# A change to a kernel

A Trainium2 kernel in raw Bass. Each change is traced through the code before it is run; then its result is given, and at the end why.

## The inputs

From the reference program:

~~~python
D_MODEL = 1024
BATCH = 1
SEQ = 256
DEPTH = 2
HEAD_DIM = 64
N_MIX_HEADS = D_MODEL // HEAD_DIM
A_Q_HEADS = N_MIX_HEADS // 2
A_KV_HEADS = 2
B_Q_HEADS = N_MIX_HEADS - A_Q_HEADS
B_KV_HEADS = 2
MIX_WIDTH = (A_Q_HEADS + B_Q_HEADS) * HEAD_DIM
QA_W = A_Q_HEADS * HEAD_DIM
KVA_W = A_KV_HEADS * HEAD_DIM
QB_W = B_Q_HEADS * HEAD_DIM
KVB_W = B_KV_HEADS * HEAD_DIM
IN_WIDTH = QA_W + 2 * KVA_W + QB_W + 2 * KVB_W
SPLITS = [QA_W, QA_W + KVA_W, QA_W + 2 * KVA_W, QA_W + 2 * KVA_W + QB_W,
          QA_W + 2 * KVA_W + QB_W + KVB_W]
BLOCK = 128
WINDOW = 128
GRID_W = 64
ROPE_THETA = 10000.0
ROPE_FREQS = HEAD_DIM // 4
PEER_HEADS = 8
PEER_NKEYS = 128
PEER_EXPERTS = PEER_NKEYS * PEER_NKEYS
PEER_DKEY = 256
PEER_TOPK = 16
PEER_CHUNK = 128
DEEPNORM_ALPHA = (2.0 * DEPTH) ** 0.25
DEEPNORM_BETA = (8.0 * DEPTH) ** -0.25
LN_EPS = 1e-5
RMS_EPS = 1e-6
NEG_INF = -1e30
DEPTH_2 = 1
CTX_LEN = 256
H_RET = 4
RET_DK = 128
RET_DV = 128
RET_W = H_RET * RET_DV
H_GDN = 4
def setup_inputs(seed=0):
    out = dict(first_inputs(seed))
    for name, value in second_inputs(seed + 1).items():
        if name != "x":
            out[name + "_2"] = value
    return out
def setup_inputs(seed=0):
    import zlib
    import numpy as np
    out = dict(_drawn_inputs(seed))
    spreads = {}
    factors = {'qn_g': 5.567,
     'kn_g': 4.302,
     'sink': 8.0,
     'gn_a_g': 3.649,
     'gn_b_g': 3.804,
     'norm_mix_post_2': 4.389,
     'norm_ffn_post_2': 6.248,
     'ret_gn_w_2': 5.081,
     'gdn_norm_w_2': 3.755}
    for name, (base, spread) in spreads.items():
        noise = np.random.default_rng([zlib.crc32(name.encode()), seed]).standard_normal(out[name].shape)
        drawn = base * np.exp(spread * noise) if base else spread * noise
        out[name] = jnp.asarray(drawn.astype(out[name].dtype))
    for name, factor in factors.items():
        out[name] = (out[name] * factor).astype(out[name].dtype)
    return out
~~~

## The kernel

This version passes the check below. Parts that the changes do not touch are left out, as marked.

~~~python
import concourse.bass as bass
from concourse import mybir
from contextlib import ExitStack
from itertools import chain
P = 128
ALU = mybir.AluOpType
ACT = mybir.ActivationFunctionType
F32 = mybir.dt.float32
U32 = mybir.dt.uint32
AX = mybir.AxisListType.X
T, D, NC_ = 256, 1024, 2
LAYERS = 2
# ... lines 13 to 34 left out
        self.e, self.sem, self.at, self.n, self.seen = e, sem, at, 0, {}
    def wait_ge(self, sem, value):
        if value and self.seen.get(sem.num, 0) < value:
            self.seen[sem.num] = value
            self.e.wait_ge(sem, value)
    def done(self, ins, *names):
        ins.then_inc(self.sem, 1)
        self.n += 1
        self.tell(*names)
    def tell(self, *names):
        for name in names:
            self.at.put(name, self.sem, self.n)
class Vector(Engine):
    def tt(self, o, a, b, op, *names, chain=True):
        if chain:
            self.wait_ge(self.sem, self.n)
        self.done(self.e.tensor_tensor(o, a, b, op), *names)
    def ts(self, o, a, s1, s2, op0, op1, *names, chain=True):
        if chain:
            self.wait_ge(self.sem, self.n)
        if op1 is None:
            self.done(self.e.tensor_scalar(o, a, s1, None, op0), *names)
        else:
            self.done(self.e.tensor_scalar(o, a, s1, s2, op0, op1), *names)
# ... lines 59 to 61 left out
        self.done(self.e.scalar_tensor_tensor(out=o, in0=a, scalar=s, in1=b, op0=op0, op1=op1), *names)
# ... lines 63 to 65 left out
    def cp(self, o, a, *names):
        self.wait_ge(self.sem, self.n)
        self.done(self.e.tensor_copy(o, a), *names)
# ... lines 69 to 76 left out
        self.done(self.e.max(out=o, in_=a), *names)
# ... lines 78 to 83 left out
        self.done(self.e.match_replace(out=o, in_to_replace=m, in_values=a, imm_value=x), *names)
# ... lines 85 to 89 left out
    def cp(self, o, a, *names):
        self.act(o, a, ACT.Copy, *names)
class Gpsimd(Engine):
    def tt(self, o, a, b, op, *names):
        self.wait_ge(self.sem, self.n)
        self.done(self.e.tensor_tensor(o, a, b, op), *names)
# ... lines 96 to 107 left out
    def mm(self, o, lhsT, rhs, start=True, stop=True):
        return self.e.matmul(o, lhsT, rhs, start=start, stop=stop, skip_group_check=True)
# ... lines 110 to 126 left out
def run(*gens):
    for _ in together(*gens):
        pass
# ... lines 130 to 146 left out
def idle(n):
    for _ in range(n):
        yield
class Side:
    def __init__(self, x, ar, o, t, rows, convs, convs2=(), convs3=()):
        def v(name, n, form, **k):
            return ar(o[name], 1024 * n).rearrange(form, **k)
        self.x, self.tag, self.ar, self.t = x, "x" if x else "ctx", ar, t
# ... lines 155 to 162 left out
    def T(self, i, n=1):
# ... lines 164 to 179 left out
LAST_CHUNK = 6
# ... lines 181 to 196 left out
        self.ysh = two(4352, 2048)
# ... lines 198 to 200 left out
        self.hsh = ar(15104, 512)
        self.sums = [two(6400, 2048), two(8448, 2048)]
# ... lines 203 to 205 left out
def build(nc, d, out):
    import numpy as np
    ctx = ExitStack()
    with ctx:
        def sb(name, n, dt=F32):
            return ctx.enter_context(nc.sbuf_tensor(name, [P, n], dt))
        def sem(name):
            return ctx.enter_context(nc.semaphore(name))
        y_dram = out.rearrange("(c p) n -> p c n", p=P)
        s_pe, s_dve, s_act, s_pool, s_sp = (sem(f"{x}_done") for x in ("pe", "dve", "act", "pool", "sp"))
        s_in, s_out = sem("inputs_loaded"), sem("output_stored")
        s_x0, s_cst = [sem(f"x{c}_loaded") for c in range(2)], sem("constants_loaded")
        ring_sems = [sem(f"ring{i}_loaded") for i in range(RING)]
        gath_sems = [sem(f"gather{i}_landed") for i in range(GATHERS)]
        piece_sems = [[sem(f"piece{w}_{i}_loaded") for i in range(PLACES)] for w in range(2)]
# ... lines 221 to 227 stand in the diff
        h_sb = sb("h", 2048)
        hT_sb = sb("hT", 2048)
        ring = sb("ring", RING * 1024)
        arena = sb("arena", ARENA)
# ... lines 232 to 252 left out
        def ar(o, n):
            assert o + n <= ARENA
            return arena[:, o:o + n]
        def R(i, k):
            return ring[:, i * 1024:(i + k) * 1024]
# ... lines 258 to 262 left out
        st = {n: sm(8) for n in ("sum", "ss", "rs")}
        sc8 = {n: sm(8) for n in ("e10", "e20", "e11", "e21", "ea", "css", "crs", "css2", "crs2", "css3", "crs3")}
# ... lines 265 to 268 left out
        modT, cmT = sm(48), sm(16)
# ... lines 270 to 274 left out
        at = Counts()
# ... lines 276 to 279 left out
        hcT = ar(14720, 2048).rearrange("p (k t) -> p k t", k=8)
# ... lines 281 to 302 left out
        def tensor_program(pe):
            def fresh(*name, among=range(8)):
                b, old = pe.bank(*name, among=among)
                if old:
                    pe.wait_ge(*at("out", *old))
                return b
# ... lines 309 to 312 left out
            def turn_pairs(tag, src_of, nk, *ready, among=range(8)):
                n = 0
                for c in range(2):
# ... lines 316 to 322 stand in the diff
                            yield
            def rows_mm(tag, xT, w, n, *ready, nk=8, woff=0, wstride=512, grain=8, among=range(8)):
# ... lines 325 to 533 left out
            def conv_features(s, xT, kinds, lane, among, *ready):
                cvv = s.conv_scratch(lane)[1].rearrange("p (m t) -> p m t", m=4)
                for a, name, area, f0 in kinds:
# ... lines 537 to 551 left out
                    for c in range(2):
# ... lines 553 to 555 left out
# ... lines 556 to 562 stand in the diff
# ... lines 563 to 571 left out
                for cc in range(2):
                    pe.wait_ge(*at("out", s.tag, "Gk", "T", cc, 0))
# ... lines 574 to 644 left out
            def context_rows():
                s = ctx_side
# ... lines 647 to 653 stand in the diff
                yield from gate_columns(s, hcT, OTHERS)
            def context_states():
# ... lines 656 to 660 left out
                return chain(lane(0), lane(1))
# ... lines 662 to 668 stand in the diff
                    chain(idle(4), conv_features(s, hT, s.conv_blocks3, 2, (6, 7), *ready)), idle(4))
                lane_b = R(0, 7)
# ... lines 671 to 677 left out
                def gates():
                    for p in range(GATE_PHASES):
                        for j in gates_at(p):
                            b = fresh("gate", j, among=(7,))
                            pe.wait_ge(*at("loaded", "gate", j))
# ... lines 683 to 688 left out
                run(gdn_lane(0, [s.T(i) for i in range(13)], (0, 1, 2)),
                    gdn_lane(1, [lane_b[:, 512 * i:512 * (i + 1)] for i in range(13)], (3, 4, 5)),
# ... lines 691 to 711 stand in the diff
                    for j in range(4):
                        t = pe.mm(b[:, j * P:(j + 1) * P], scr[:, j * P:(j + 1) * P], ident)
                    pe.done(t, ("ps", tag, "gate", i))
            def moe():
# ... lines 716 to 730 stand in the diff
                    t = pe.mm(b[:, 0:64], C("ones"), m.Mk[:, c, :], c == 0, c == 1)
                pe.done(t, ("ps", "sizes"))
                for c in range(2):
                    b = fresh("rank", c)
# ... lines 735 to 755 stand in the diff
# ... lines 756 to 760 left out
                rest = (1, 2, 3, 4, 5, 6, 7)
                def one_hots(wave, chunk, places, columns, ranks, b):
                    pe.wait_ge(*at("onehot", wave, chunk))
# ... lines 764 to 770 left out
                def slots():
                    for g in range(3):
                        b = fresh("slots", 0, g, among=(0,))
                        by = 3 if g < 2 else 1
                        for k in range(by):
                            chunk = 3 * g + k
                            places = range(4 * (chunk % 2), 4 * (chunk % 2) + 4)
                            one_hots(0, chunk, places, range(k, 4 * by, by), STEPS[12 * g + k:12 * g + 4 * by:by], b)
                            yield
                        pe.tell(("ps", "slots", 0, g))
                        yield
# ... lines 782 to 786 left out
                def experts(wave, more):
                    steps = WAVES[wave]
                    def turn(s):
                        for k0 in (0, 4):
                            b = fresh("xT", wave, s, k0, among=rest)
                            pe.wait_ge(*at("rows", wave, s))
# ... lines 793 to 807 left out
                    def turn_hidden(s):
                        b = fresh("hT", wave, s, among=rest)
                        pe.wait_ge(*at("hidden", wave, s))
# ... lines 811 to 828 left out
                    for s in range(len(steps) + 1):
# ... lines 830 to 834 left out
                        if s >= 1:
                            down(s - 1)
                        if s < len(steps):
# ... lines 838 to 844 stand in the diff
# ... lines 845 to 849 left out
# ... lines 850 to 856 stand in the diff
                    peer(l, chain(modulation(0, 4), context_rows(),
                                  conv_features(ctx_side, hcT, ctx_side.conv_blocks, 0, OTHERS), idle(5),
# ... lines 859 to 862 left out
        def vector_program(v):
            def take(o, *name):
                v.wait_ge(*at("ps", *name))
                v.cp(o, tile_of(*name)[:, :], ("out", *name))
# ... lines 867 to 1158 left out
                v.ts(dec[:, 4:8], rd[:, 4:8], col, None, ALU.mult, None, ("decay",))
# ... lines 1160 to 1168 stand in the diff
            def row_features(s):
                yield from idle(3 * len(s.row_blocks) + (0 if s.x else 2))
# ... lines 1171 to 1319 left out
                v.tt(S, S, tile_of(*g, "S")[:, :], ALU.add, ("out", *g, "S"))
# ... lines 1321 to 1344 left out
                v.tt(S, S, tile_of(*g, "S")[:, :], ALU.add, ("out", *g, "S"))
# ... lines 1346 to 1363 left out
            def second():
# ... lines 1365 to 1385 left out
                def gates():
                    for p in range(GATE_PHASES):
                        yield
                        for j in gates_at(p):
                            if j < 4:
                                x = (rg, gz)[j // 2][:, :, 256 * (j % 2):256 * (j % 2) + 256]
                                v.wait_ge(*at("gate sigmoid", j))
                                v.tt(x, x, tile_of("gate", j)[:, :].rearrange("p (c n) -> p c n", c=2), ALU.mult,
                                     ("out", "gate", j))
# ... lines 1395 to 1397 left out
                yT = ar(3072, 2048).rearrange("p (k t) -> p k t", k=8)
                mg = ar(5120, 2048).rearrange("p (c n) -> p c n", c=2)
                mo = ar(12288, 2048).rearrange("p (c n) -> p c n", c=2)
                nw = R(17, 1)
                def out_norm(kind, c, y, g, o, mean, n):
# ... lines 1403 to 1416 left out
                    v.wait_ge(*at("y rstd", kind, c))
                    v.tt(heads(y, 4), heads(y, 4), bc(r4, 2, P), ALU.mult)
                    v.tt(y, y, g[:, c, :], ALU.mult, ("y", kind, c))
# ... lines 1420 to 1425 stand in the diff
                            g = gt[:, c, r * 1024 + i * 512:r * 1024 + i * 512 + 512]
                            m = mg[:, c, i * 512:(i + 1) * 512]
                            v.wait_ge(*at("ps", "merge", r, i, c))
                            for j in range(2):
                                v.wait_ge(*at("out", "gate", 2 * (2 + 2 * r + i) + j))
                            ps = tile_of("merge", r, i, c)[:, :]
                            if r == 0:
# ... lines 1433 to 1466 stand in the diff
                m = moe_side
                for c in range(2):
                    v.wait_ge(*at("router exp", c))
                    v.ts(m.sg[:, c, :], m.sg[:, c, :], 1.0, None, ALU.add, None)
                    v.recip(m.sg[:, c, :], m.sg[:, c, :])
                    v.wait_ge(*at("loaded", "router bias"))
# ... lines 1473 to 1480 left out
                for c in range(2):
# ... lines 1482 to 1492 left out
# ... lines 1493 to 1501 stand in the diff
# ... lines 1502 to 1528 left out
                def one_hots(chunk, first, by):
                    if chunk > 1:
                        v.wait_ge(*at("used", "onehot", 0, chunk - 2))
# ... lines 1532 to 1539 left out
                    v.cp(m.ST[:, part], tile_of("slots", wave, g)[:, 0:2 * n].rearrange("p (e x) -> p e x", x=2),
                         ("out", "slots", wave, g))
# ... lines 1542 to 1547 left out
                def slots():
                    for g in range(3):
                        one_hots(3 * g, 8 + 8 * g, 2)
                        yield
                        if g < 2:
                            one_hots(3 * g + 1, 32 + 16 * g, 4)
                            yield
                            one_hots(3 * g + 2, 4 * g, 1)
                            yield
                            ig = rows(0, g, 12 * g, 12).rearrange("p (a b) -> p a b", b=3)
                            iy, r = (x.rearrange("p (a b) -> p a b", b=7)
                                     for x in (m.iy[:, 0:28], sr[:, 28 * g:28 * g + 28]))
                            for k, x0, x1 in ((0, 0, 2), (1, 2, 6), (2, 6, 7)):
                                v.tt(iy[:, :, x0:x1], bc(ig[:, :, k], 2, x1 - x0), r[:, :, x0:x1], ALU.add)
                            v.cp(m.add_to[:, 28 * g:28 * g + 28], m.iy[:, 0:28], ("slots", 0, g))
                        else:
                            ig = rows(0, g, 24, 4)
                            v.tt(heads(m.iy[:, 0:8], 4), bc(ig, 2, 2), heads(sr[:, 56:64], 4), ALU.add)
                            v.cp(m.add_to[:, 56:64], m.iy[:, 0:8], ("slots", 0, g))
                        yield
                def slots_again():
                    for k, (rs, first) in enumerate(zip(AGAIN, AGAIN_FROM)):
                        v.wait_ge(*(at("used", "onehot", 1, k - 8) if k > 7 else at("used", "onehot", 0, LAST_CHUNK)))
# ... lines 1571 to 1580 left out
                def experts(wave, more):
# ... lines 1582 to 1597 left out
                    def turn_hidden(s):
# ... lines 1599 to 1601 left out
# ... lines 1602 to 1607 stand in the diff
# ... lines 1608 to 1610 left out
                    for s in range(len(steps) + 1):
# ... lines 1612 to 1616 left out
                        if s >= 1:
                            down(s - 1)
                        if s < len(steps):
# ... lines 1620 to 1628 stand in the diff
# ... lines 1629 to 1637 left out
# ... lines 1638 to 1650 stand in the diff
# ... lines 1651 to 1658 left out
        def scalar_program(a):
            def take(o, *name):
                a.wait_ge(*at("ps", *name))
                a.cp(o, tile_of(*name)[:, :], ("out", *name))
# ... lines 1663 to 1689 left out
            def rms(tag, xn, src, ss, *ready):
                for c in range(2):
                    for r in ready:
                        a.wait_ge(*at(*r, c))
                    a.act(xn[:, c, :], src[:, c, :], ACT.Square, (tag, "sq", c), accum_out=ss[:, c:c + 1])
# ... lines 1695 to 1912 left out
            def second():
# ... lines 1914 to 1935 left out
                def gates():
                    for p in range(GATE_PHASES):
                        yield
                        for j in gates_at(p):
                            a.wait_ge(*at("ps", "gate", j))
                            ps = tile_of("gate", j)[:, :].rearrange("p (c n) -> p c n", c=2)
# ... lines 1942 to 1948 left out
                yT = ar(3072, 2048).rearrange("p (k t) -> p k t", k=8)
                mo = ar(12288, 2048).rearrange("p (c n) -> p c n", c=2)
# ... lines 1951 to 1953 left out
                run(turned(yT[:, 0:4, :], ("yT", 0), 4), turned(yT[:, 4:8, :], ("yT", 1), 4))
                run(turned(hT, ("mgT",), 8))
                for c in range(2):
                    take(mo[:, c, 512:1024], "mo", 1, c)
                add_gated("mix", mo, ar(8192, 2048).rearrange("p (c n) -> p c n", c=2))
                xn2 = ar(16384, 2048).rearrange("p (c n) -> p c n", c=2)
# ... lines 1960 to 1968 stand in the diff
                    a.wait_ge(*at("ps", "router", c))
                    a.act(m.sg[:, c, :], tile_of("router", c)[:, 0:64], ACT.Exp, ("router exp", c), ("out", "router", c),
                          scale=-1.0)
# ... lines 1972 to 1981 stand in the diff
                    steps = WAVES[wave]
                    def turn(s):
# ... lines 1984 to 1986 left out
                        for j in range(4):
                            k = 4 + j
                            a.act(m.XT[s % 2][:, k * P:(k + 1) * P], tile_of("xT", wave, s, 4)[:, j * P:(j + 1) * P],
                                  ACT.Identity, ("out", "xT", wave, s, 4), chain=False,
                                  bias=m.sh2[:, k:k + 1], scale=gs2[:, k:k + 1])
                    def up(s):
                        if s >= 2:
                            a.wait_ge(*at("hidden", wave, s - 2))
                        a.wait_ge(*at("ps", "up", wave, s))
# ... lines 1996 to 2001 stand in the diff
# ... lines 2002 to 2020 left out
# ... lines 2021 to 2029 stand in the diff
# ... lines 2030 to 2036 left out
        def gpsimd_program(g):
            mhalf = C("mhalf")
# ... lines 2039 to 2044 stand in the diff
                for c in range(2):
                    rsqrt(asm[f"rs{c}"], ("rope var", l, c), "rope rstd", l, c)
# ... lines 2047 to 2133 left out
            def context_rows():
# ... lines 2135 to 2141 stand in the diff
                yield from idle(5)
            def context_states():
# ... lines 2144 to 2147 left out
                        yield
# ... lines 2149 to 2155 stand in the diff
                def gdn_lane(dr, TT):
# ... lines 2157 to 2159 left out
                    gdn_lane(1, [lane_b[:, 512 * i:512 * (i + 1)] for i in range(13)]))
# ... lines 2161 to 2180 stand in the diff
                        g.e.indirect_dma_start(out=m.xg[s % 4], out_offset=None, in_=x_tab, in_offset=index(m.row_of, s),
# ... lines 2182 to 2187 stand in the diff
                            i = 2 if wave else n % 2
# ... lines 2189 to 2210 left out
                seen = dict(g.seen)
# ... lines 2212 to 2218 stand in the diff
            for l in range(LAYERS):
# ... lines 2220 to 2226 left out
        def sync_program(sp):
            def load(o, src, sem, *names, after=()):
                for name in after:
                    sp.wait_ge(*at(*name))
                sp.e.dma_start(o, src).then_inc(sem, 16)
                counts[sem.num] = counts.get(sem.num, 0) + 16
                for name in names:
                    at.put(name, sem, counts[sem.num])
            def block(i, k, src, *names, after=(), sems=ring_sems):
                load(R(i, k)[:, 0:src.shape[-1]], src, sems[i], *names, after=after)
            def row(i, r, *names, after=()):
                block(i, 1, d["rows"][r:r + 1, :].to_broadcast([P, D]), *names, after=after)
            def rows_of(x):
                return x.rearrange("(c p) n -> p c n", p=P)
            def modulate(blocks, before):
                for i in blocks:
                    block(16, 4, d["w_mod"][i], ("loaded", "w_mod", i),
                          after=[("used", "w_mod", i - 1) if i > blocks[0] else before])
# ... lines 2245 to 2298 left out
            for j in range(12):
                block(13 + 2 * (j % 2), 2, d["w_gates"][j], ("loaded", "gate", j),
                      after=[("used", "gate", j - 2)] if j > 1 else [("used", "x", "Rv"), ("used", "x", "Rq")])
            block(13, 4, d["w_gdn_out"], ("loaded", "merge", 1), after=[("used", "gate", 10), ("used", "gate", 11)])
# ... lines 2303 to 2309 stand in the diff
            m = moe_side
# ... lines 2311 to 2324 stand in the diff
                    src = d["w_down"][bass.ds(e.pop(rank), 1), :, :] if part == 2 else \
                        d["w_gu"][bass.ds(e[rank], 1), :, 2048 * part:2048 * part + 2048]
                    old = [("used", "piece", wave, *PIECES[wave][n - PLACES][0:2])] if n >= PLACES else before(n)
# ... lines 2328 to 2334 stand in the diff
            over = sp.e.value_load(flag[0:1, 0:1], min_val=0, max_val=1)
            seen = dict(sp.seen)
# ... lines 2337 to 2347 stand in the diff
        vector_program(Vector(stand_in, s_dve, at))
# ... lines 2349 to 2351 left out
        at.known = True
        block = ctx.enter_context(nc.Block())
# ... lines 2354 to 2402 left out
    rows = np.full((P, 64), 1000.0)
# ... lines 2404 to 2409 left out
    at, o = {}, 0
    for k, v in t.items():
        at[k] = (o, v.shape[1])
        o += v.shape[1]
    return at, o, np.ascontiguousarray(np.concatenate([v.astype(f) for v in t.values()], 1))
# ... lines 2415 to 2428 left out
    rows = [a["ln_in_g"], a["ln_in_b"]]
# ... lines 2430 to 2460 left out
    r["w_o2"] = tiles(a["w_o_2"][0])
# ... lines 2462 to 2478 left out
    for name, rows in TABLES.items():
# ... lines 2480 to 2483 left out
~~~

## The check

Each version is built for the chip and then run in the instruction-level simulator with its race detector on. The run must end, and the outputs must be finite and agree with the reference within bounds. A version can fail by a data race, a semaphore race, a deadlock, NaN or inf, wrong values, a read of memory that it has not written, or a refusal by the build. The simulator fills memory that was never written with NaN and refuses most reads of bytes that still belong to an earlier tile.

## Change 1, to the kernel above

~~~diff
--- before.py
+++ after.py
@@ -221,7 +221,7 @@
         s_post = sem("post_loaded")
         xg_sems = [[sem(f"rows{w}_{i}_landed") for i in range(4)] for w in range(2)]
         s_gab, s_ctx = sem("gab_loaded"), sem("context_loaded")
-        s_x, s_tab, s_yin = sem("rows_stored"), sem("sums_zeroed"), sem("sums_loaded")
+        s_x, s_tab, s_yin = sem("rows_stored"), sem("sums_started"), [sem(f"sums{c}_loaded") for c in range(2)]
         s_y = [sem(f"rows_added{w}") for w in range(3)]
         x_tab, y_tab = d["x_tab"], d["y_tab"]
         flag = ctx.enter_context(nc.sbuf_tensor("flag", [P, 1], U32))
@@ -316,7 +316,7 @@
                     for k0 in range(0, nk, 4):
                         b = fresh(*tag, c, k0, among=among)
                         for name in ready:
-                            pe.wait_ge(*at(*name))
+                            pe.wait_ge(*at(*name[:-1], c if name[-1] == "each" else name[-1]))
                         turn4(b, lambda k: src_of(c, k), k0, *tag, c, k0)
                         n += 1
                         if n % 2 == 0:
@@ -556,7 +556,7 @@
                         yield
                     if a != 1:
                         yield from turn_pairs((s.tag, name, "T"), lambda c, k, a=a: s.GG[:, a, c, k * P:(k + 1) * P], 4,
-                                              ("unit", s.tag, name, 0), ("unit", s.tag, name, 1), among=among)
+                                              ("unit", s.tag, name, "each"), among=among)
             def gdn_chunk(s, dr, c, TT, among):
                 tri = C("triF") if dr == 0 else C("triB")
                 GR, Dm, DT, Am, AT, Xm, XT, Pm, U, WT, kk, vn, qe = TT
@@ -647,7 +647,7 @@
                 xn = s.T(0, 4).rearrange("p (c n) -> p c n", c=2)
                 for _ in range(3):
                     yield
-                yield from turn_pairs(("hcT",), lambda c, k: xn[:, c, k * P:(k + 1) * P], 8, ("hc", 0), ("hc", 1),
+                yield from turn_pairs(("hcT",), lambda c, k: xn[:, c, k * P:(k + 1) * P], 8, ("hc", "each"),
                                       among=OTHERS)
                 ready = [("out", "hcT", c, k0) for c in range(2) for k0 in (0, 4)]
                 yield from row_features(s, hcT, OTHERS, *ready)
@@ -662,7 +662,7 @@
             def second():
                 s = x_side
                 xn = s.T(0, 4).rearrange("p (c n) -> p c n", c=2)
-                run(turn_pairs(("hxT",), lambda c, k: xn[:, c, k * P:(k + 1) * P], 8, ("hx", 0), ("hx", 1)))
+                run(turn_pairs(("hxT",), lambda c, k: xn[:, c, k * P:(k + 1) * P], 8, ("hx", "each")))
                 ready = [("out", "hxT", c, k0) for c in range(2) for k0 in (0, 4)]
                 run(row_features(s, hT, (0, 1), *ready), conv_features(s, hT, s.conv_blocks, 0, (2, 3), *ready),
                     conv_features(s, hT, s.conv_blocks2, 1, (4, 5), *ready), gate_columns(s, hT, (6, 7), *ready),
@@ -691,21 +691,21 @@
                     ret_lane(), gates())
                 yT = ar(3072, 2048).rearrange("p (k t) -> p k t", k=8)
                 mg = ar(5120, 2048).rearrange("p (c n) -> p c n", c=2)
-                run(turn_pairs(("yT", 0), lambda c, k: s.Oret[:, c, k * P:(k + 1) * P], 4, ("y", 0, 0), ("y", 0, 1)),
-                    turn_pairs(("yT", 1), lambda c, k: s.Ogdn[:, c, k * P:(k + 1) * P], 4, ("y", 1, 0), ("y", 1, 1)))
+                run(turn_pairs(("yT", 0), lambda c, k: s.Oret[:, c, k * P:(k + 1) * P], 4, ("y", 0, "each")),
+                    turn_pairs(("yT", 1), lambda c, k: s.Ogdn[:, c, k * P:(k + 1) * P], 4, ("y", 1, "each")))
+                gate_rows("mix", ar(8192, 1024))
                 for r, area in ((0, 0), (1, 13)):
                     for i in range(2):
                         run(rows_mm(("merge", r, i), yT[:, r * 4:r * 4 + 4, :], R(area, 4), 512, ("loaded", "merge", r),
                                     ("out", "yT", r, 0, 0), ("out", "yT", r, 1, 0), nk=4, woff=i * 512, wstride=1024))
-                run(turn_pairs(("mgT",), lambda c, k: mg[:, c, k * P:(k + 1) * P], 8, ("mg",)))
+                run(turn_pairs(("mgT",), lambda c, k: mg[:, c, k * P:(k + 1) * P], 8, ("mg", "each")))
                 ready = [("out", "mgT", c, k0) for c in range(2) for k0 in (0, 4)]
                 for i, area in ((1, 0), (0, 7)):
                     run(rows_mm(("mo", i), hT, R(area, 4), 512, ("loaded", "w_o2", i), *ready))
-                add_gated("mix", ar(8192, 1024))
                 xn2 = ar(16384, 2048).rearrange("p (c n) -> p c n", c=2)
-                run(turn_pairs(("h2T",), lambda c, k: xn2[:, c, k * P:(k + 1) * P], 8, ("h2", 0), ("h2", 1)))
+                run(turn_pairs(("h2T",), lambda c, k: xn2[:, c, k * P:(k + 1) * P], 8, ("h2", "each")))
                 moe()
-            def add_gated(tag, scr):
+            def gate_rows(tag, scr):
                 for i in range(2):
                     b = fresh(tag, "gate", i)
                     pe.wait_ge(*at(tag, "gate", i))
@@ -716,15 +716,19 @@
                 m = moe_side
                 ready = [("out", "h2T", c, k0) for c in range(2) for k0 in (0, 4)]
                 run(rows_mm(("router",), hT, R(19, 1), 64, ("loaded", "router"), *ready, wstride=64))
-                for f in range(4):
+                shared = [None, None]
+                def shared_up(f):
                     if f % 2 == 0:
-                        b = fresh("shared", f // 2)
+                        shared[f // 2] = fresh("shared", f // 2)
                         pe.wait_ge(*at("loaded", "w_sh gate"))
+                    b = shared[f // 2]
                     for k in range(8):
                         t = pe.mm(b[:, (f % 2) * 256:(f % 2 + 1) * 256], R(12, 4)[:, k * 512 + f * P:k * 512 + (f + 1) * P],
                                   hT[:, k, :], k == 0, k == 7)
                     if f % 2:
                         pe.done(t, ("ps", "shared", f // 2))
+                shared_up(0)
+                shared_up(1)
                 b = fresh("sizes")
                 for c in range(2):
                     pe.wait_ge(*at("Mk", c))
@@ -735,21 +739,24 @@
                     if c == 1:
                         pe.mm(b[:, 0:64], C("ones"), m.Mk[:, 0, :], True, False)
                     pe.done(pe.mm(b[:, 0:64], C("up"), m.Mk[:, c, :], c == 0, True), ("ps", "rank", c))
+                shared_up(2)
                 for c in range(2):
                     b = fresh("RWT", c)
                     pe.wait_ge(*at("RW", c))
                     pe.done(pe.tr(b[:, 0:P], m.RW[:, c, :], ident), ("ps", "RWT", c))
-                hv = m.hsh.rearrange("p (f t) -> p f t", f=2)
-                pe.wait_ge(*at("hidden", "shared"))
-                pe.wait_ge(*at("loaded", "w_sh"))
-                for c in range(2):
-                    for n in range(2):
-                        b = fresh("ysh", c, n)
-                        for f in range(2):
-                            t = pe.mm(b[:, :], hv[:, f, c * P:(c + 1) * P],
-                                      R(16, 2)[:, f * 1024 + n * 512:f * 1024 + n * 512 + 512], f == 0, f == 1)
-                        pe.done(t, ("ps", "ysh", c, n))
-                pe.tell(("used", "w_sh"))
+                shared_up(3)
+                def shared_down():
+                    hv = m.hsh.rearrange("p (f t) -> p f t", f=2)
+                    pe.wait_ge(*at("hidden", "shared"))
+                    pe.wait_ge(*at("loaded", "w_sh"))
+                    for c in range(2):
+                        for n in range(2):
+                            b = fresh("ysh", c, n, among=rest)
+                            for f in range(2):
+                                t = pe.mm(b[:, :], hv[:, f, c * P:(c + 1) * P],
+                                          R(16, 2)[:, f * 1024 + n * 512:f * 1024 + n * 512 + 512], f == 0, f == 1)
+                            pe.done(t, ("ps", "ysh", c, n))
+                    pe.tell(("used", "w_sh"))
                 by_rank = [fresh("by rank", x) for x in range(2)]
                 pe.wait_ge(*at("permutation"))
                 for c in range(2):
@@ -838,7 +845,9 @@
                             turn_hidden(s)
                 more = slots()
                 advance(more, 4)
+                shared_down()
                 experts(0, more)
+                gate_rows("ffn", ar(2304, 1024))
                 pe.wait_ge(*at("over"))
                 for x in range(2):
                     pe.wait_ge(*at("first wave", x))
@@ -850,7 +859,6 @@
                 with pe.e.Else():
                     pe.e.sem_inc(pe.sem, pe.n - first)
                 pe.seen = seen
-                add_gated("ffn", ar(12544, 1024))
             for l in range(LAYERS):
                 attention(l)
                 if l == 0:
@@ -1160,9 +1168,9 @@
             def rms(tag, xn, src, ss, rs, *ready):
                 for c in range(2):
                     v.wait_ge(*at(tag, "sq", c))
-                v.ts(rs[:, 0:2], ss[:, 0:2], 1.0 / D, 1e-6, ALU.mult, ALU.add, (tag, "var"))
-                v.wait_ge(*at(tag, "rstd"))
-                for c in range(2):
+                    v.ts(rs[:, c:c + 1], ss[:, c:c + 1], 1.0 / D, 1e-6, ALU.mult, ALU.add, (tag, "var", c))
+                for c in range(2):
+                    v.wait_ge(*at(tag, "rstd", c))
                     for r in ready:
                         v.wait_ge(*at(*r))
                     v.ts(xn[:, c, :], src[:, c, :], rs[:, c:c + 1], None, ALU.mult, None, (tag, c))
@@ -1420,6 +1428,8 @@
                 run(out_norm(0, 0, s.Oret[:, 0, :], rg, 0, True, 0), out_norm(0, 1, s.Oret[:, 1, :], rg, 0, True, 1),
                     out_norm(1, 0, s.Ogdn[:, 0, :], gz, 512, False, 2), out_norm(1, 1, s.Ogdn[:, 1, :], gz, 512, False, 3))
                 run(turned(yT[:, 0:4, :], ("yT", 0), 4), turned(yT[:, 4:8, :], ("yT", 1), 4))
+                mix_gate = ar(7168, 1024)
+                gate_rows("mix", modT[:, 16:24], mix_gate, ar(8192, 512), R(18, 1))
                 for r in range(2):
                     for i in range(2):
                         for c in range(2):
@@ -1433,34 +1443,34 @@
                                 v.tt(m, g, ps, ALU.mult, ("out", "merge", r, i, c))
                             else:
                                 v.tt(g, g, ps, ALU.mult, ("out", "merge", r, i, c))
-                                v.tt(m, m, g, ALU.add, ("mg",))
+                                v.tt(m, m, g, ALU.add, ("mg", c))
                 run(turned(hT, ("mgT",), 8))
                 for c in range(2):
                     take(mo[:, c, 0:512], "mo", 0, c)
                 for c in range(2):
                     v.wait_ge(*at("out", "mo", 1, c))
-                add_gated("mix", mo, modT[:, 16:24], ar(7168, 1024), ar(8192, 2048).rearrange("p (c n) -> p c n", c=2),
-                          R(18, 1))
+                add_gated("mix", mo, mix_gate)
                 xn2 = ar(16384, 2048).rearrange("p (c n) -> p c n", c=2)
                 rms("h2", xn2, h, st["ss"], st["rs"])
                 v.wait_ge(*at("gs2"))
                 run(turned_affine(hT, ("h2T",), gs2, modT[:, 24:32]))
                 moe()
-            def add_gated(tag, y, gate, gb, scr, w):
+            def gate_rows(tag, gate, gb, scr, w):
                 for i in range(2):
                     if i:
                         v.wait_ge(*at("ps", tag, "gate", 0))
                     for j in range(4):
                         k = 4 * i + j
-                        v.cp(scr[:, 0, j * P:(j + 1) * P], gate[:, k:k + 1].to_broadcast([P, P]), (tag, "gate", i))
+                        v.cp(scr[:, j * P:(j + 1) * P], gate[:, k:k + 1].to_broadcast([P, P]), (tag, "gate", i))
                     take(gb[:, i * 512:(i + 1) * 512], tag, "gate", i)
                 v.wait_ge(*at("loaded", tag, "post"))
                 v.tt(gb, gb, w, ALU.mult, (tag, "gated"))
+            def add_gated(tag, y, gb):
                 for c in range(2):
                     v.wait_ge(*at(tag, "sq", c))
-                v.ts(st["rs"][:, 0:2], st["ss"][:, 0:2], 1.0 / D, 1e-6, ALU.mult, ALU.add, (tag, "var"))
-                v.wait_ge(*at(tag, "rstd"))
-                for c in range(2):
+                    v.ts(st["rs"][:, c:c + 1], st["ss"][:, c:c + 1], 1.0 / D, 1e-6, ALU.mult, ALU.add, (tag, "var", c))
+                for c in range(2):
+                    v.wait_ge(*at(tag, "rstd", c))
                     v.stt(y[:, c, :], y[:, c, :], st["rs"][:, c:c + 1], gb, ALU.mult, ALU.mult)
                     v.tt(h[:, c, :], h[:, c, :], y[:, c, :], ALU.add, (tag, "h", c))
             def moe():
@@ -1493,9 +1503,6 @@
                     v.max8(m.m8, cb)
                     v.replace8(cb, m.m8, cb, -2e38)
                     v.ts(cb, cb, -1e38, None, ALU.is_lt, None, ("Mk", c))
-                v.wait_ge(*at("out", "shared", 1))
-                v.tt(m.hsh, m.ysh[:, 0, 0:512], m.ysh[:, 0, 512:1024], ALU.mult)
-                v.tt(m.hsh, m.hsh, m.ysh[:, 1, 0:512], ALU.mult, ("hidden", "shared"))
                 for c in range(2):
                     v.tt(m.Wt[:, c, :], m.sg[:, c, :], m.Mk[:, c, :], ALU.mult)
                     v.red(m.ssum[:, c:c + 1], m.Wt[:, c, :])
@@ -1602,6 +1609,8 @@
                         v.cp(m.hidT[s % 2], tile_of("hT", wave, s)[:, 0:256], ("out", "hT", wave, s))
                     def down(s):
                         v.wait_ge(*at("ps", "down", wave, s, 0))
+                        if s < 2 and wave == 0:
+                            v.wait_ge(*at("zeros stored"))
                         if s >= 2:
                             for x in range(2):
                                 v.wait_ge(*at("added", wave, s - 2, x))
@@ -1620,9 +1629,15 @@
                             turn_hidden(s)
                 more = slots()
                 advance(more, 4)
+                v.wait_ge(*at("out", "shared", 1))
+                v.tt(m.hsh, m.ysh[:, 0, 0:512], m.ysh[:, 0, 512:1024], ALU.mult)
+                v.tt(m.hsh, m.hsh, m.ysh[:, 1, 0:512], ALU.mult, ("hidden", "shared"))
                 for c in range(2):
                     take(m.ysh[:, c, 0:512], "ysh", c, 0)
                 experts(0, more)
+                v.wait_ge(*at("used", "onehot", 0, LAST_CHUNK))
+                gate = hT_sb[:, D:2 * D]
+                gate_rows("ffn", modT[:, 40:48], gate, ar(2304, 512), hT_sb[:, 0:D])
                 v.wait_ge(*at("over"))
                 for x in range(2):
                     v.wait_ge(*at("first wave", x))
@@ -1638,13 +1653,10 @@
                 v.seen = seen
                 v.tell(("second wave",))
                 y0, y1 = m.sums
-                v.wait_ge(*at("loaded", "sums"))
-                for c in range(2):
-                    v.tt(y0[:, c, :], y0[:, c, :], y1[:, c, :], ALU.add)
-                    v.wait_ge(*at("out", "ysh", c, 1))
-                    v.tt(y0[:, c, :], y0[:, c, :], m.ysh[:, c, :], ALU.add, ("y sum", c))
-                add_gated("ffn", y0, modT[:, 40:48], ar(10496, 1024), ar(12544, 2048).rearrange("p (c n) -> p c n", c=2),
-                          hT_sb[:, 0:D])
+                for c in range(2):
+                    v.wait_ge(*at("loaded", "sums", c))
+                    v.tt(y0[:, c, :], y0[:, c, :], y1[:, c, :], ALU.add, ("y sum", c))
+                add_gated("ffn", y0, gate)
             run(*(layer_norm_parts(0, (c,), R(16, 1), R(17, 1), (("ln0", 0), ("ln0", 1))) for c in range(2)))
             v.tell(("used", "ln0"))
             v.wait_ge(*at("consts"))
@@ -1960,9 +1972,9 @@
                 rms("h2", xn2, h, st["ss"], ("mix", "h"))
                 run(turned_affine(hT, ("h2T",), gs2, modT[:, 24:32]))
                 moe()
-            def add_gated(tag, y, scr):
+            def add_gated(tag, y, scr, *ready):
                 a.wait_ge(*at(tag, "gated"))
-                rms(tag, scr, y, st["ss"])
+                rms(tag, scr, y, st["ss"], *ready)
             def moe():
                 m = moe_side
                 for c in range(2):
@@ -1972,10 +1984,11 @@
                 a.wait_ge(*at("ps", "shared", 0))
                 a.act(m.ysh[:, 0, 0:512], tile_of("shared", 0)[:, :], ACT.Sigmoid)
                 a.cp(m.ysh[:, 0, 512:1024], tile_of("shared", 0)[:, :], ("out", "shared", 0))
-                take(m.ysh[:, 1, 0:512], "shared", 1)
                 for c in range(2):
                     a.wait_ge(*at("ps", "RWT", c))
                     a.cp(m.RWT[:, c, :], tile_of("RWT", c)[:, 0:P], ("out", "RWT", c))
+                take(m.ysh[:, 1, 0:512], "shared", 1)
+                a.wait_ge(*at("hidden", "shared"))
                 for c in range(2):
                     take(m.ysh[:, c, 512:1024], "ysh", c, 1)
                 def experts(wave):
@@ -1996,6 +2009,8 @@
                         a.act(m.sgm[s % 2], tile_of("up", wave, s)[:, 0:256], ACT.Sigmoid, ("up sigmoid", wave, s))
                     def down(s):
                         a.wait_ge(*at("ps", "down", wave, s, 1))
+                        if s < 2 and wave == 0:
+                            a.wait_ge(*at("zeros stored"))
                         a.wait_ge(*at("out", "slots", wave, 0 if wave else s // 12))
                         if s >= 2:
                             for x in range(2):
@@ -2021,9 +2036,7 @@
                 with a.e.Else():
                     a.e.sem_inc(a.sem, a.n - first)
                 a.seen = seen
-                for c in range(2):
-                    a.wait_ge(*at("y sum", c))
-                add_gated("ffn", m.sums[0], ar(12544, 2048).rearrange("p (c n) -> p c n", c=2))
+                add_gated("ffn", m.sums[0], ar(12544, 2048).rearrange("p (c n) -> p c n", c=2), ("y sum",))
             for c in range(2):
                 squares(0, c, ar(0, 1024))
             for l in range(LAYERS):
@@ -2039,6 +2052,9 @@
             def rsqrt(x, after, *name):
                 g.wait_ge(*at(*after))
                 g.tt(x, x, mhalf[:, 0:x.shape[-1]], ALU.pow, name)
+            def rsqrt_by_chunk(x, tag):
+                for c in range(2):
+                    rsqrt(x[:, c:c + 1], (tag, "var", c), tag, "rstd", c)
             def attention(l):
                 proj = ar(0, 3072).rearrange("p (c n) -> p c n", c=2)
                 rot = ar(18432, 1280).rearrange("p (c n) -> p c n", c=2)
@@ -2135,7 +2151,7 @@
                 s = ctx_side
                 yield
                 yield
-                rsqrt(sc8["crs"][:, 0:2], ("hc", "var"), "hc", "rstd")
+                rsqrt_by_chunk(sc8["crs"], "hc")
                 for _ in range(3):
                     yield
                 yield from row_features(s)
@@ -2149,7 +2165,7 @@
                 return chain(lane(0), lane(1))
             def second():
                 s = x_side
-                rsqrt(st["rs"][:, 0:2], ("hx", "var"), "hx", "rstd")
+                rsqrt_by_chunk(st["rs"], "hx")
                 run(row_features(s), conv_features(s, s.conv_blocks, 0), conv_features(s, s.conv_blocks2, 1),
                     chain(idle(4), conv_features(s, s.conv_blocks3, 2)))
                 lane_b = R(0, 7)
@@ -2161,20 +2177,19 @@
                 for n in range(4):
                     rsqrt(asm[f"mr{n % 2}"][:, 4 * (n // 2):4 * (n // 2) + 4], ("y var", n // 2, n % 2),
                           "y rstd", n // 2, n % 2)
-                rsqrt(st["rs"][:, 0:2], ("mix", "var"), "mix", "rstd")
-                rsqrt(st["rs"][:, 0:2], ("h2", "var"), "h2", "rstd")
+                rsqrt_by_chunk(st["rs"], "mix")
+                rsqrt_by_chunk(st["rs"], "h2")
                 moe()
             def moe():
                 m = moe_side
                 g.wait_ge(*at("h2", 1))
-                g.done(g.e.memset(ar(6400, 4096), 0.0), ("rows zero",))
+                g.done(g.e.memset(ar(12544, 2048), 0.0), ("rows zero",))
                 added = [0, 0, 0]
                 def experts(wave):
                     steps = WAVES[wave]
                     index = lambda table, n: bass.IndirectOffsetOnAxis(ap=table[:, n:n + 1], axis=0)
                     def fetch(s):
                         g.wait_ge(*at("x stored"))
-                        g.wait_ge(*at("tables"))
                         g.wait_ge(*at("slots", wave, 0 if wave else s // 12))
                         if s >= 4:
                             g.wait_ge(*at("ps", "xT", wave, s - 4, 4))
@@ -2182,6 +2197,7 @@
                                                bounds_check=T - 1, oob_is_err=False).then_inc(xg_sems[wave][s % 4], 16)
                         at.put(("rows", wave, s), xg_sems[wave][s % 4], 16 * (s // 4 + 1))
                     def add(s):
+                        g.wait_ge(*at("tables"))
                         for o in range(2):
                             g.wait_ge(*at("out", "down", wave, s, o))
                         for n in range(FIRST[wave][s], FIRST[wave][s] + len(steps[s])):
@@ -2212,7 +2228,7 @@
                 with g.e.If(over > 0):
                     experts(1)
                 g.seen = seen
-                rsqrt(st["rs"][:, 0:2], ("ffn", "var"), "ffn", "rstd")
+                rsqrt_by_chunk(st["rs"], "ffn")
             g.wait_ge(*at("consts"))
             for c in range(2):
                 rsqrt(st["rs"][:, c:c + 1], ("var", 0, c), "rstd", 0, c)
@@ -2303,7 +2319,7 @@
             block(0, 4, d["w_ret_out"], ("loaded", "merge", 0), after=[("used", "lane_b")])
             block(19, 1, d["w_router"], ("loaded", "router"))
             block(0, 4, d["w_o2"][1], ("loaded", "w_o2", 1), after=[("used", "merge", 0, 1)])
-            block(7, 4, d["w_o2"][0], ("loaded", "w_o2", 0), after=[("mg",)])
+            block(7, 4, d["w_o2"][0], ("loaded", "w_o2", 0), after=[("mg", 0), ("mg", 1)])
             block(12, 4, d["w_gu_sh"], ("loaded", "w_sh gate"), after=[("used", "merge", 1, 1)])
             block(16, 2, d["w_down_sh"], ("loaded", "w_sh"))
             block(18, 1, d["router_bias"].to_broadcast([P, 64]), ("loaded", "router bias"), after=[("mix", "gated")])
@@ -2311,14 +2327,15 @@
             for c in range(2):
                 sp.wait_ge(*at("h2", c))
             load(rows_of(x_tab), ar(16384, 2048).rearrange("p (c n) -> p c n", c=2), s_x, ("x stored",))
-            load(rows_of(y_tab), ar(6400, 4096).rearrange("p (c n) -> p c n", c=4), s_tab, ("tables",),
-                 after=[("rows zero",)])
-            load(hT_sb[:, 0:D], d["rows"][14:15, :].to_broadcast([P, D]), s_post, ("loaded", "ffn", "post"),
-                 after=[("used", "w_sh")])
+            load(rows_of(y_tab[T:2 * T, :]), ar(12544, 2048).rearrange("p (c n) -> p c n", c=2), s_tab,
+                 ("zeros stored",), after=[("rows zero",)])
             def weights(wave, before):
                 sp.wait_ge(*at("order"))
                 e = {}
                 for n, (s, part, i) in enumerate(PIECES[wave]):
+                    if wave == 0 and n == 9:
+                        load(rows_of(y_tab[0:T, :]), m.ysh, s_tab, ("tables",),
+                             after=[("out", "ysh", c, i) for c in range(2) for i in range(2)])
                     rank = WAVES[wave][s][i]
                     if part == 0:
                         e[rank] = sp.e.value_load(m.expert[0:1, rank:rank + 1], min_val=0, max_val=63) if at.known else 0
@@ -2328,7 +2345,9 @@
                     load(piece(wave, s, part, i), src.rearrange("a p n -> (a p) n"), piece_sems[wave][n % PLACES],
                          ("loaded", "piece", wave, s, part, i), after=old)
             weights(0, lambda n: [("used", "mo", 1)] if n < 3 else [("used", "mo", 0)] if n < 6 else
-                    [("used", "w_sh")] if n < 9 else [("used", "w_sh"), ("used", "router bias")] if n == 9 else [("x stored",)])
+                    [("ps", "shared", 1)] if n < 8 else [("used", "w_sh"), ("used", "router bias")] if n < 10 else [("x stored",)])
+            load(hT_sb[:, 0:D], d["rows"][14:15, :].to_broadcast([P, D]), s_post, ("loaded", "ffn", "post"),
+                 after=[("ps", "shared", 1)])
             sp.wait_ge(*at("over"))
             for x in range(2):
                 sp.wait_ge(*at("first wave", x))
@@ -2337,11 +2356,12 @@
             with sp.e.If(over > 0):
                 weights(1, lambda n: [])
             sp.seen = seen
-            for x in range(2):
-                load(m.sums[x], rows_of(y_tab[x * T:(x + 1) * T, :]), s_yin, ("loaded", "sums"), after=[("second wave",)])
             for c in range(2):
-                sp.wait_ge(*at("ffn", "h", c))
-            load(y_dram, h, s_out, ("stored",))
+                for x in range(2):
+                    load(m.sums[x][:, c, :], y_tab[x * T + c * P:x * T + (c + 1) * P, :], s_yin[c], ("loaded", "sums", c),
+                         after=[("second wave",)])
+            for c in range(2):
+                load(out[c * P:(c + 1) * P, :], h[:, c, :], s_out, ("stored",), after=[("ffn", "h", c)])
             sp.wait_ge(*at("stored"))
         stand_in = StandIn()
         tensor_program(Tensor(stand_in, s_pe, at, banks, where))
~~~

### Trace

1. Hunks in diff order.
- Names: `s_tab` is renamed; `s_yin` becomes two semaphores.
- `turn_pairs`: accepts "each". `conv_features`, `hcT`, `hxT`, `yT`, `mgT` and `h2T` use it.
- PE `second`: `gate_rows("mix", ar(8192, 1024))` moves before the merges.
- PE `moe`: `shared_up` is split into four pieces. `shared_down` moves after `advance(more, 4)` and uses banks 1 to 7. The ffn gate transposes move after `experts(0, more)`.
- Vector: `rms` works per chunk, the mix gate is built earlier, and `mg` is signalled per c. `hsh` is built later, `down` waits on "zeros stored", and the ffn gate goes to `hT_sb[:, D:2*D]`. The last sum has two terms.
- Scalar: the `shared 1` take is moved, a "hidden shared" wait and a "zeros stored" wait are added, and y sum is waited per chunk.
- GpSimd: `rsqrt_by_chunk`; the memset moves to `ar(12544, 2048)`; the "tables" wait moves from `fetch` to `add`.
- Sync: zeros go to `y_tab[T:2T]`, `ysh` goes to `y_tab[0:T]` at n == 9, and the piece conditions change. The post load moves after `weights(0)`. Sums are loaded and the output stored per chunk.

2. Does "each" resolve? For c=0, `at(*name[:-1], c if name[-1] == "each" else name[-1])` turns ("h2","each") into ("h2",0), and c=1 gives ("h2",1). The name ("out","hT",0,4) would keep its 4. Vector `rms` writes `(tag, c)`, and the merge loop now writes `("mg", c)` with i=1 last, so the final put covers both halves of m for that c. The sync load waits on ("mg",0) and ("mg",1). The names agree.

3. Is the per-chunk rstd ordered? Vector c=0 writes `rs[:, 0:1]` as (tag,"var",0), then waits for square 1 and writes column 1. GpSimd waits var 0, raises column 0 to the power, then takes column 1. Vector reads each column after ("rstd", c). The columns are disjoint, and scalar's squares wait on neither. For h2 after mix, vector's own chained order puts the `stt` reads of `rs` before the new `ts`. No cycle and no clash.

4. Does the mix gate's move fit? PE order is yT, `gate_rows`, merge; vector order is turned yT, `gate_rows`, merge. For i=1 vector waits ("ps","mix","gate",0) before rewriting the scratch. It writes 7168..8191 and 8192..8703, while mg is 5120..7167. The place of `gt` (4096 columns, read in the merges) is in lines left out, so an overlap at 8192 cannot be shown or excluded. The loading of R(18) is also in lines left out.

5. Shared expert data: PE f=0,1 gives ("ps","shared",0), and f=2,3 gives shared 1. Scalar fills `ysh[:,0,:]` and then `ysh[:,1,0:512]`. Vector waits ("out","shared",1), makes hsh and signals hidden. Scalar waits ("hidden","shared") before overwriting the 512:1024 halves, and vector overwrites its halves after its own reads. Every byte of ysh is written before the table store, which waits for all four outs.

6. Can this hang? Vector and PE each take four steps of `slots` (chunks 0, 1, 2 and the group end) before the shared part. Chunk 2 needs ("used","onehot",0,0), which PE gives in its first step. Scalar waits on hidden, and those four steps print no scalar dependence. Sync n=8 waits ("used","w_sh") from `shared_down`; n=6 and 7 wait ("ps","shared",1). GpSimd `fetch` needs x stored and slots; `add(0)` needs tables, issued by sync before piece 9. No cycle appears.

7. Ring space: `w_sh gate` is R(12,4). Its last reader is f=3, whose completion is ("ps","shared",1), so pieces 6 and 7 may replace it. The ffn post row goes over hT's lower half after the same event. Router and shared matmuls are hT's printed readers, and PE matmuls complete in order.

8. Zeros: the memset writes 12544..14591 after ("h2",1), so mo at 12288..14335 is spent by then. The DMA waits "rows zero". Both `down` halves wait ("zeros stored") for s 0 and 1 in wave 0, which implies the output buffers lie there. That protection rests on what value the wait carries.

9. The values on `s_tab`: `load` adds 16 to `counts[sem.num]` and puts the names at that count. The first load, from `ar(12544, 2048)`, gives ("zeros stored") at 16. The second, from `m.ysh`, gives ("tables") at 32. Tables at 32 needs both full counts, so `add` is safe. Is 16 reached only by the first? That needs the second load to be issued after the first has completed.

10. Follow sync between the two. After the zero store it waits "order", then issues pieces 0 to 8. Their conditions are ("used","mo",1), ("used","mo",0), ("ps","shared",1), ("used","w_sh") and ("used","router bias"). The `before(n)` clauses reach n ≥ 10, so PLACES exceeds 9 and no reuse wait arises. At n == 9 the store's `after` is the four ysh outs. Those come from PE, vector and scalar work on hsh, w_sh and ysh, and none of it waits for the zero store. The first wait for it is in `down(0)`, after the ysh takes on both engines.

11. So both DMAs may be in flight on `s_tab` together. The Trainium skill's DMA page says completion is not FIFO per issuing engine. It also says two DMAs in flight sharing one semaphore let a wait pass early, since each adds up to 16 separate increments. For instance, 9 from the zeros and 7 from ysh add up to 16. "x stored" does not help either, being an earlier DMA.

12. `s_yin[c]` takes two loads of 16, but the last put is 32 and only 32 is waited for. `s_out` reaches 32 and "stored" is 32. Both are sound.

13. The ffn gate: vector waits ("used","onehot",0,LAST_CHUNK) and writes the scratch `ar(2304, 512)` and hT's upper half, which suggests the one-hots live in one of them. `slots_again` writes one-hots too, waiting on the same last chunk. If wave 1 runs after this write, the gate could be damaged. The placement and the call are left out, and wave 1 runs only when `over > 0`. Possible only.

14. Weighing: the second store on `s_tab` is issued without a wait for the first on every build, whatever the data. The gt overlap and the one-hot damage rest on unseen lines and would show later as wrong values. The forecast is a semaphore race on `s_tab` in wave 0's first `down`, with a pass left if the DMAs are held to be ordered.

Verdict before the run: it fails with a semaphore race (chance of passing: 27 in 100).

### Result

The version failed with a data race.

~~~text
RaceCondition: Single-core race (core 0)
WRITE(arena) without proper synchronization with prior op READ(arena) which is Activation instruction #1949, but this WRITE is only synchronized with Activation instructions through #1946.
Prior Instruction I-12021 : ACT Activation wait:S[act_done]>=1948 out=[dt.float32@arena_set+8192:[[22528, 128], [1, 1024]], dt.float32@small_set+532:[[1000, 128], [1, 1]]] in=[dt.float32@arena_set+12288:[[22528, 128], [1, 1024]], 0, 1, 0] func=ActivationFunctionType.Square  update:S[act_done]++1
Current Instruction I-18001 : DVE TensorCopy wait:S[dve_done]>=2086 out=[dt.float32@arena_set+12288:[[22528, 128], [1, 512]]] in=[dt.float32@ps0_set:[[512, 128], [1, 512]]]  update:S[dve_done]++1
~~~

## Trying a fix

The current instruction, I-18001, is vector's copy from ps0 into arena 12288..12799, so `take(mo[:, 0, 0:512], "mo", 0, 0)`. The prior, I-12021, is scalar's Square over 12288..13311 into 8192, Activation #1949. Its own wait of 1948 covers scalar's two takes of "mo" 1, #1947 and #1948; vector was synchronized only through #1946. Scalar's `add_gated` waits just for ("mix", "gated"). That came after vector's `mo` takes until change 1 moved `gate_rows` before the merges, so the square can read a half not yet written. Scalar must wait for ("out", "mo", 0, c); the new `*ready` supplies it, as the ffn call does with "y sum", and keeps the early gate. Step 11's separate unordered increments on `s_tab` also remain; the patch makes the `ysh` store wait for "zeros stored".

~~~diff
--- before.py
+++ after.py
@@ -1968,5 +1968,5 @@
                 for c in range(2):
                     take(mo[:, c, 512:1024], "mo", 1, c)
-                add_gated("mix", mo, ar(8192, 2048).rearrange("p (c n) -> p c n", c=2))
+                add_gated("mix", mo, ar(8192, 2048).rearrange("p (c n) -> p c n", c=2), ("out", "mo", 0))
                 xn2 = ar(16384, 2048).rearrange("p (c n) -> p c n", c=2)
                 rms("h2", xn2, h, st["ss"], ("mix", "h"))
@@ -2336,5 +2336,5 @@
                     if wave == 0 and n == 9:
                         load(rows_of(y_tab[0:T, :]), m.ysh, s_tab, ("tables",),
-                             after=[("out", "ysh", c, i) for c in range(2) for i in range(2)])
+                             after=[("zeros stored",)] + [("out", "ysh", c, i) for c in range(2) for i in range(2)])
                     rank = WAVES[wave][s][i]
                     if part == 0:
~~~

Each square now follows vector's copy of its chunk, and vector's takes wait for no square, so no cycle arises. The second store on `s_tab` is issued only after the count of 16 is complete, so its increments follow those that the waits for 16 count; the zero store needs only the memset. No count or space changes. The remaining risk is a later overlap in left-out lines, such as the one-hots beside the ffn gate; a pass is more likely than not. Chance of passing: 71 in 100.

The patched version failed with a semaphore race.

~~~text
SemaphoreRace: PE (I-28318) increments semaphore 100:pe_done from 1241 to 1569 and is not ordered after DVE (I-18840)'s wait for it >= 1241, which can be met by PE (I-26447) (incremented it to 1241) and also by this update: on hardware the wait may pass after either.
~~~

### A second try, on top of the first

The first data race is gone and nothing names `s_tab`; a fault it hid now shows. `pe_done` going from 1241 to 1569 is `pe.e.sem_inc(pe.sem, pe.n - first)` in the Else: 328 steps of a skipped wave. I-26447 is likely the last transpose group of `gate_rows("ffn", ...)`, which change 1 moved before the branch, and I-18840 vector's wait for it. "first wave" covers the experts' downs, not these later transposes, so the bulk increment follows neither the count of 1241 nor the wait. The tensor engine must see its own count complete first. The same slip stands in vector, where ("ffn", "gated") is now its last increment before the branch and scalar waits for it afterwards. A self-wait after each `gate_rows` keeps the early gate.

~~~diff
--- before.py
+++ after.py
@@ -849,4 +849,5 @@
                 experts(0, more)
                 gate_rows("ffn", ar(2304, 1024))
+                pe.wait_ge(pe.sem, pe.n)
                 pe.wait_ge(*at("over"))
                 for x in range(2):
@@ -1639,4 +1640,5 @@
                 gate = hT_sb[:, D:2 * D]
                 gate_rows("ffn", modT[:, 40:48], gate, ar(2304, 512), hT_sb[:, 0:D])
+                v.wait_ge(v.sem, v.n)
                 v.wait_ge(*at("over"))
                 for x in range(2):
~~~

Each bulk increment now follows all earlier increments of its own engine, so no wait for a lower count can be met by it in their place. A self-wait needs only instructions already issued, so it adds no cycle, and neither changes a count. What remains is step 13's doubt, the gate beside later one-hots, and any overlap resting on left-out lines; a pass is likelier than not. Chance of passing: 77 in 100.

The patched version passed the check.

The pass confirms the `mo` wait and that a self-wait on PE answers the bulk-increment report; the patched version was not run on a chip. It cures both reported faults and keeps the early gates. The "zeros stored" wait and vector's self-wait were never run alone, so neither is proven needed. The first makes sync's `ysh` store, and everything sync issues after it, depend on the zero store; a semaphore of its own for the zero store would avoid that. The reading of I-26447 is inferred from the counts and the program order, and the try calls it only likely. Vector's branch stands in left-out lines, so the claim that vector has the same slip is inferred too. The try says that the tensor engine must see its own count complete; that is one cure. A PE wait for ("out", "ffn", "gate", 1) would also do, because it puts the bulk increment after vector's wait.

## Why change 1 failed

The rule that decides the first fault follows from the code: a signal does not vouch for what its engine does after it. Before the change, `(tag, "gated")` was signalled inside vector's `add_gated`, after both `mo` 0 takes, and so protected scalar's read of them. The Trainium skill's architecture page says the engines run in parallel and unsynced access is a real hazard, so a chip could sum squares of old data and get a wrong rstd (not run).

The second fault has its own rule. An increment that a wait did not count is safe if it is ordered after the wait, or after the increments that the wait counted. The Trainium skill's PSUM page says that an increment on a sequencer instruction, such as a trailing nop, can fire while a matmul is still in flight. Program order in PE's queue therefore does not hold back the Else's `sem_inc`. Before the change, the ffn transposes came after the branch, so that increment had none of them to overtake.

The trace in hindsight. Step 4 followed `gate_rows("mix", ...)` to its new place and compared buffer ranges, but never asked who waits on `(tag, "gated")`. The scalar line `a.wait_ge(*at(tag, "gated"))` stands in the diff beside the new `*ready`, which the ffn call fills with `("y sum",)` and the mix call leaves empty. Step 3 also looked at the squares only through `rs`, not their source.

Step 13 treated the moved ffn gate only as a question of bytes. The lines `pe.e.sem_inc(pe.sem, pe.n - first)` and, for scalar, `a.e.sem_inc(a.sem, a.n - first)` are printed, so a block moved in front of the branch called for a check of what orders its last increment before the bulk one. The trace asks this nowhere.

Step 14 ranked the race in the wait for 16 on `s_tab` first, and as a forecast of this failure it was wrong. Both `s_tab` loads wait for work that follows the `mo` takes, so the reported race comes earlier. The first run stopped at the `mo` race and both later runs contained the added wait. Step 13's possible damage by second-wave one-hots rests on lines that are not printed; the pass does not settle it, since it may have skipped wave 1.

To carry over. When a block that ends in a signal is moved earlier, list every waiter on that signal and check which accesses, formerly issued before it, the waiter relied on it to cover; if the block now stands before a branch with a bulk increment, check too that the bulk increment is ordered after the block's own increments or after every wait for them.
